# A change to a kernel

A Trainium2 kernel in raw Bass. Each change is traced through the code before it is run; then its result is given, and at the end why.

## The inputs

From the reference program:

~~~python
D_MODEL = 1024
BATCH = 1
SEQ = 256
DEPTH = 1
DEC_BATCH = 1
DEC_SEQ = 1024
PAST_LEN = 128
GLA_HEADS = 4
GLA_DK = D_MODEL // 8
GLA_DV = D_MODEL // 4
GLA_QK_W = GLA_HEADS * GLA_DK
GLA_V_W = GLA_HEADS * GLA_DV
GLA_RANK = 16
GLA_TAU = 16.0
GLA_CHUNK = 64
DILATED_GROUPS = ((128, 1), (512, 4), (2048, 16))
N_GROUPS = len(DILATED_GROUPS)
ATT_HEADS = 4
ATT_HD = 128
ATT_W = N_GROUPS * ATT_HEADS * ATT_HD
ATT_OUT_W = ATT_HEADS * ATT_HD
ATT_QBLOCK = 64
NEG_INF = -1e30
D_FF = 4 * D_MODEL
PLE_DIM = 256
RMS_EPS = 1e-6
IN_SIZES = (GLA_QK_W, GLA_QK_W, GLA_V_W, GLA_V_W, GLA_RANK, GLA_RANK,
            ATT_W, ATT_W, ATT_W, D_MODEL, D_MODEL)
D_IN = sum(IN_SIZES)
kernel_name = "hybrid_gla_dilated_attn_encoder"
_drawn_inputs = setup_inputs
def setup_inputs(seed: int = 0) -> dict:
    key = jax.random.key(seed)
    ks = jax.random.split(key, 24)
    f32 = jnp.float32
    def nrm(k, shape, scale):
        return jax.random.normal(k, shape, f32) * scale
    def gain(k, shape):
        return 1.0 + 0.05 * jax.random.normal(k, shape, f32)
    return {
        "x_prompt": nrm(ks[0], (BATCH, SEQ, D_MODEL), 1.0),
        "x_sample": nrm(ks[1], (DEC_BATCH, DEC_SEQ, D_MODEL), 1.0),
        "p_prompt": nrm(ks[2], (DEPTH, BATCH, SEQ, PLE_DIM), 1.0),
        "p_sample": nrm(ks[3], (DEPTH, DEC_BATCH, DEC_SEQ, PLE_DIM), 1.0),
        "norm_mix_g": gain(ks[4], (D_MODEL,)),
        "w_in": nrm(ks[5], (D_MODEL, D_IN), D_MODEL ** -0.5),
        "gla_wa2_f": nrm(ks[6], (GLA_RANK, GLA_QK_W), GLA_RANK ** -0.5),
        "gla_ba_f": nrm(ks[7], (GLA_QK_W,), 0.1),
        "gla_wa2_b": nrm(ks[8], (GLA_RANK, GLA_QK_W), GLA_RANK ** -0.5),
        "gla_ba_b": nrm(ks[9], (GLA_QK_W,), 0.1),
        "gla_norm_g": gain(ks[10], (GLA_DV,)),
        "attn_qnorm_g": gain(ks[11], (N_GROUPS, ATT_HD)),
        "attn_knorm_g": gain(ks[12], (N_GROUPS, ATT_HD)),
        "w_branch_a": nrm(ks[13], (GLA_V_W, D_MODEL), GLA_V_W ** -0.5),
        "w_branch_b": nrm(ks[14], (ATT_OUT_W, D_MODEL), ATT_OUT_W ** -0.5),
        "w_out": nrm(ks[15], (D_MODEL, D_MODEL), D_MODEL ** -0.5),
        "norm_mlp_g": gain(ks[16], (D_MODEL,)),
        "w_mlp1": nrm(ks[17], (D_MODEL, D_FF), D_MODEL ** -0.5),
        "w_mlp2": nrm(ks[18], (D_FF, D_MODEL), D_FF ** -0.5),
        "norm_ple_g": gain(ks[19], (D_MODEL,)),
        "w_ple_gate": nrm(ks[20], (D_MODEL, D_MODEL), D_MODEL ** -0.5),
        "w_ple_proj": nrm(ks[21], (PLE_DIM, D_MODEL), PLE_DIM ** -0.5),
    }
def setup_inputs(seed=0):
    import zlib
    import numpy as np
    out = dict(_drawn_inputs(seed))
    spreads = {}
    factors = {'gla_ba_f': 5.698,
     'gla_ba_b': 5.756,
     'gla_norm_g': 3.433,
     'attn_qnorm_g': 8.0,
     'attn_knorm_g': 8.0,
     'norm_ple_g': 26.935}
    for name, (base, spread) in spreads.items():
        noise = np.random.default_rng([zlib.crc32(name.encode()), seed]).standard_normal(out[name].shape)
        drawn = base * np.exp(spread * noise) if base else spread * noise
        out[name] = __import__('jax').numpy.asarray(drawn.astype(out[name].dtype))
    for name, factor in factors.items():
        out[name] = (out[name] * factor).astype(out[name].dtype)
    return out
~~~

## The kernel

This version passes the check below. Parts that the changes do not touch are left out, as marked.

~~~python
from contextlib import ExitStack
import concourse.bass as bass
from concourse import mybir
ALU = mybir.AluOpType
ACT = mybir.ActivationFunctionType
F32 = mybir.dt.float32
FR = mybir.dt.float32r
U8 = mybir.dt.uint8
I32 = mybir.dt.int32
P = 128
MAP_BYTES = 212832
EPS = 1e-6
# ... lines 13 to 16 left out
    def value(self):
        self.n += 1
        return self.base + self.n + 1
    def enter(self, i, per):
        self.before, self.per, self.n = self.n, per, 0
# ... lines 22 to 25 left out
def encoder(nc, a, out_p, out_s):
    D = a["x_sample"].shape[2]
    TS, TP = a["x_sample"].shape[1], a["x_prompt"].shape[1]
    T = TS + TP
    KT = D // P
# ... lines 31 to 64 left out
        for (t0, s0), (t1, s1) in zip(STEPS_AT, STEPS_AT[1:]):
# ... lines 66 to 69 left out
    assert steps_to(TICKS) == 24 * SLOTS
    LATEST = {(4, 0): 131, (6, 0): 203}
    def evacuation_ticks():
        at = {}
        for q in range(3 * SLOTS):
            t, c = divmod(q, 3)
            tick = max(tick_of(24 * t + 8 * c + 7) + 1, LATEST.get((t, c), 0), max(at, default=0) + 1)
            at[tick] = (t, c)
        return at
    EVACUATED = evacuation_ticks()
    SPLIT = {{2: 60, 4: 106, 6: 178, 8: 245}.get(t, tick_of(24 * t) + 1): t for t in range(SLOTS)}
    with ExitStack() as ctx:
        first = {}
        def sem(name, start=1):
            s = ctx.enter_context(nc.semaphore(name))
            first[s] = start
            return s
        base = (nc.sbuf_base + 31) // 32 * 32
        ctx.enter_context(nc.sbuf_tensor("whole_map", [P, MAP_BYTES // 4], F32))
        ROW = T * 4
        O_HLO = KT * ROW
        O_WHI = 2 * KT * ROW
        O_WLO = O_WHI + 8192
        O_RAW = O_WLO + 8192
        O_WORK = O_RAW + 4096
        O_SMALL = O_WORK + 18 * ROW
        def at(name, shape, dt, off):
            return nc.alloc_sbuf_tensor_at(name, shape, dt, offset=base + off)
        act_hi = at("act_hi", [P, KT, T], FR, 0)
        act_lo = at("act_lo", [P, KT, T], FR, O_HLO)
        w_hi = at("w_hi", [P, 2, 1024], FR, O_WHI)
        w_lo = at("w_lo", [P, 2, 1024], FR, O_WLO)
        w_raw = at("w_raw", [P, 1024], F32, O_RAW)
        work = at("work", [P, 18, T], F32, O_WORK)
        z = work[:, 0:6, :]
        ar = work[:, 6:18, :]
        x_in = at("x_in", [P, NT, 1024], F32, O_WORK)
        val_hi = [at(f"val_hi{b}", [P, KT, COLS], FR, O_WORK + r * ROW) for b, r in enumerate((10, 1))]
# ... lines 108 to 113 stand in the diff
        sq_parts = at("sq_parts", [P, 2, T], FR, O_WORK + 6 * ROW)
        oq_parts = at("oq_parts", [P, T], FR, O_WORK + 12 * ROW)
        ob_hi = at("ob_hi", [P, 4, T], FR, O_WORK)
        ob_lo = at("ob_lo", [P, 4, T], FR, O_WORK + 4 * ROW)
        merged = work[:, 8:16, :]
        xres = work[:, 0:8, :]
        p_hi = at("p_hi", [P, 2, T], FR, 0)
        stage = at("stage", [P, 16, T], F32, 0)
        p_lo = at("p_lo", [P, 2, T], FR, O_WORK + 16 * ROW)
        x_pieces = at("x_pieces", [P, 16, 4, 320], FR, 0)
        x_m4 = at("x_m4", [P, 4, 2, 2, 320], FR, O_WORK + 8 * ROW)
        x_m2 = at("x_m2", [P, 4, 2, 2, 320], FR, O_WORK + 12 * ROW)
        x_pieces_f = at("x_pieces_f", [P, 16, 4, 320], F32, 0)
        x_m4_f = at("x_m4_f", [P, 4, 2, 2, 320], F32, O_WORK + 8 * ROW)
        work_r = at("work_r", [P, 18, T], FR, O_WORK)
        raw_1 = at("raw_1", [P, 1024], F32, O_WHI)
        ring = [at(f"ring{r}", [P, 2, 512], FR, off) for r, off in enumerate((O_WLO, O_WHI + 4096, O_WLO + 4096))]
        ring_f = [at(f"ring_f{r}", [P, 512], F32, off + 2048) for r, off in enumerate((O_WLO, O_WHI + 4096, O_WLO + 4096))]
        def half_row(r, half):
            return work[:, r, 640 * half:640 * half + 640]
        KEPT = ([half_row(16, 0), half_row(16, 1), half_row(17, 0), half_row(17, 1)],
                [half_row(0, 1), half_row(2, 1), half_row(1, 0), half_row(3, 0)])
        T_ROWS = {5: half_row(4, 1), 6: half_row(6, 1), 4: half_row(5, 0)}
        T_ROWS_LAST = {5: KEPT[0][0], 6: KEPT[0][1], 4: KEPT[0][3]}
        op_tiles = [at("op0", [P, 8, 640], FR, O_WORK + 8 * ROW)[:], at("op1", [P, 8, 640], FR, O_WORK + 12 * ROW)[:],
                    at("op2", [P, 8, T], FR, 0)[:, :, 640:T], at("op3", [P, 8, T], FR, 8 * ROW)[:, :, 640:T]]
        op_tiles_f = [at("op0_f", [P, 8, 640], F32, O_WORK + 8 * ROW)[:], at("op1_f", [P, 8, 640], F32, O_WORK + 12 * ROW)[:],
                      at("op2_f", [P, 8, T], F32, 0)[:, :, 640:T], at("op3_f", [P, 8, T], F32, 8 * ROW)[:, :, 640:T]]
        w2_raw = at("w2_raw", [P, 4, 4, 4, 320], F32, 0)
        gate_first = at("gate_first", [P, 4, 512], F32, O_WORK + 14 * ROW)
        pos = [O_SMALL]
        def small(name, shape, dt=F32):
            size = 1
            for s in shape[1:]:
                size *= s
            size *= 1 if dt == U8 else 4
            t = at(name, shape, dt, pos[0])
            pos[0] += (size + 31) // 32 * 32
# ... lines 152 to 198 left out
        bank = [banks[:, i, :] for i in range(8)]
# ... lines 200 to 209 left out
        xn_d = dram("normed_x_scratch", [(KT - 1) * P, T])
# ... lines 211 to 233 left out
        pool_own, dve_own, act_own = sem("pool_own"), sem("dve_own"), sem("act_own")
# ... lines 235 to 246 left out
        x_sumsq, x_r, x_norm, x_tr, x_high, x_low = (
            sem("x_sumsq", 0), sem("x_r", 0), sem("x_norm", 0), sem("x_tr", 0), sem("x_high", 0), sem("x_low", 0))
# ... lines 249 to 254 left out
        prt_done, prt_read, pv_done, o_read = sem("prt_done"), sem("prt_read"), sem("pv_done"), sem("o_read")
        stt_done, stt_read, stat_stored = sem("stt_done"), sem("stt_read"), sem("stat_stored", 16)
        cst_loaded, cexp_in, cexp_out, cw_ready = sem("cst_loaded", 0), sem("cexp_in"), sem("cexp_out"), sem("cw_ready")
        cw_stored, wb_loaded, ob_ready, ob_stored = sem("cw_stored", 16), sem("wb_loaded", 0), sem("ob_ready"), sem("ob_stored", 0)
        gate_stored = sem("gate_stored", 16)
        row_stored = [sem(f"row_stored{j}", 0) for j in range(REST)]
        carry_ready = sem("carry_ready")
        head_loaded = sem("head_loaded", 0)
        lr_high = sem("lr_high", 0)
        wa2_zero, wa2_high, wa2_split = sem("wa2_zero", 0), sem("wa2_high"), sem("wa2_split")
        lr_done, y_read, prep_a, prep_d = sem("lr_done"), sem("y_read"), sem("prep_a"), sem("prep_d")
        pre_done, kdn_ready, a_ready = sem("pre_done"), sem("kdn_ready"), sem("a_ready")
        u_done, s_ready, o_done, go_copied, go_added = (
            sem("u_done"), sem("s_ready"), sem("o_done"), sem("go_copied"), sem("go_added"))
        osq_sum, osq_ready, oss_done, gate_ready, head_done, oa_stored = (
            sem("osq_sum"), sem("osq_ready"), sem("oss_done"), sem("gate_ready"), sem("head_done"), sem("oa_stored", 16))
        ob_loaded, oa_loaded = sem("ob_loaded", 0), sem("oa_loaded", 0)
        c_high, c_low = sem("c_high"), sem("c_low")
        g_loaded, g_sig = sem("g_loaded", 0), sem("g_sig")
        m_done =sem("m_done")
        m_high, m_low = sem("m_high"), sem("m_low")
        xn_loaded = [sem("xn_loaded0", 0), sem("xn_loaded1", 0)]
        xt_made, xt_stored = sem("xt_made", 0), sem("xt_stored", 0)
        x1_sq, x1_acc, x1_ss, n_ln, n_r, c_copied, op_sum = (
            sem("x1_sq"), sem("x1_acc"), sem("x1_ss"), sem("n_ln"), sem("n_r"), sem("c_copied"), sem("op_sum"))
        root_read = sem("root_read")
        pp_mul, w_scaled, sq_ple, acc_ple = sem("pp_mul"), sem("w_scaled"), sem("sq_ple"), sem("acc_ple")
        first_loaded = sem("first_loaded", 0)
        val_high, val_low, val_done, val_evac = x_high, x_low, x_tr, x_sumsq
        VAL_EVAC = 7
        X_GROUPS = ((0, 2), (2, 4), (4, 8), (8, NT))
        def x_part(q):
            return q + 1 + (1 if q < 1 else 2 if q < KT else 4)
        def value_part(j):
            return 4 * KT + j + 3
        FIRST_PART = (1, 3, KT + 3, KT + 4)
        def x_turned(q):
            return q + 1 + sum(q >= at for at in (KT, KT, 2 * KT, 2 * KT + 5, 3 * KT, 3 * KT + 5))
        def value_done(i):
            return i + 1 + (KT, KT, 2 * KT, 2 * KT + 5, 3 * KT, 3 * KT + 5, 4 * KT)[min(i, 6)]
        def copies_to(q):
            return q - q // KT - (1 if q % KT == KT - 1 else 0) + 1
        COPIES = copies_to(4 * KT - 1)
        ROOT_MADE, XN_STORED = COPIES + 1, 16 * COPIES
# ... lines 299 to 306 stand in the diff
        t_sum = sem("t_sum")
        op_stored = {1: row_stored[0], 2: row_stored[1], 3: ob_loaded, 4: oa_loaded, 5: head_loaded, 6: cst_loaded, 7: wb_loaded}
        STORED = {1: 16, 2: 16, 3: 64, 4: 16 * KT, 5: 64 * H, 6: 64 * H, 7: 48 * H}
        op_loaded, op_high, op_low = [stat_stored, cw_stored, gate_stored, oa_stored], sem("op_high"), sem("op_low")
        OP_LOADED = (16 + 128 * H, 16 + 16 * H, 16 + 48 * H, 16 + 32 * H)
        even_loaded, odd1_loaded, odd0_loaded = (
            x_loaded[0:2], x_loaded[2:4], x_loaded[4:6])
        LOADED, a21_loaded = 16, x_loaded[9]
        vw_sum, vw_high, vw_low = sem("vw_sum"), sem("vw_high"), sem("vw_low")
        v_done, v_evac, u2_added = sem("v_done"), sem("v_evac"), sem("u2_added")
        sw_sum, sw_high, sw_low = sem("sw_sum"), sem("sw_high"), sem("sw_low")
        sp_done, s_copied, s_evac, s_final, s_square = (
            sem("sp_done"), sem("s_copied"), sem("s_evac"), sem("s_final"), sem("s_square"))
        raw_loaded = [sem("raw_loaded0", 0), sem("raw_loaded1", 0)]
        x1_stored = [sem(f"x1_stored{k}", 0) for k in range(2)]
        x1_back = [g_loaded, xn_loaded[0], xn_loaded[1], ob_stored]
        VAL_STORED = 16 * VBLOCKS * NT // 5
        X1_BACK = (VAL_STORED + 32 * KT, VAL_STORED + 16 * KT, VAL_STORED + 16 * KT, 16 * H)
        p_loaded, p_tr, p_high, p_low = sem("p_loaded", 0), sem("p_tr"), sem("p_high"), sem("p_low")
        val_loaded = [raw_loaded, [first_loaded, first_loaded]]
        RAW_LOADED, FIRST_LOADED, X1_STORED = 16 * ((VBLOCKS + 1) // 2), 32 * (VBLOCKS // 2), (VAL_STORED, 0)
        xt_moved, ROOT_STORED = p_loaded, VAL_STORED + 16
        XT_FIRST_LOADED, XT_FIRST_STORED = ROOT_STORED + 80, ROOT_STORED + 144
        XT_LOADED, XT_STORED = XT_FIRST_STORED + 48, XT_FIRST_STORED + 96
        val_stored = [p_loaded, xn_loaded[0], xn_loaded[1], g_loaded, x1_stored[0]]
        pg_sig, pp_done, y_ready, yt_done, yt_read, y_stored = (
           sem("pg_sig"), sem("pp_done"), sem("y_ready"), sem("yt_done"), sem("yt_read"),
            (row_stored[2], g_mix_loaded))
        Y_STORED = 16
        last_read, last_stored = g_turned, x_loaded[6:9]
        def seqs(row):
            return row[:, 0:TS], row[:, TS:T]
        def queries(row, g, b):
            s, p = seqs(row)
            if g == 0:
                return s[:, P * b:P * b + P] if b < 8 else p[:, P * (b - 8):P * (b - 7)]
            if g == 1:
                if b < 8:
# ... lines 345 to 349 left out
        def window(g, b):
            if g == 0:
                ln, l0 = (TS, P * b) if b < 8 else (TP, P * (b - 8))
            elif g == 1 and b < 8:
# ... lines 354 to 429 left out
        T_BLOCK, BSTEP = 11, 5
# ... lines 431 to 444 left out
        T_GLA, GSTEP = 328, 6
# ... lines 446 to 448 left out
        def states_to(j):
            return sum(i not in ENDS[d] for i in range(j) for d in range(2))
        def state_at(d, j):
            return states_to(j) + (1 if d and j not in ENDS[0] else 0)
        def outputs_to(j):
            return j + sum(i not in BEGINS[1] for i in range(j))
# ... lines 455 to 478 left out
        def sums_of(g):
            i, q, m = product(g)
            return 5 * i + sum(len(weight_parts(product(7 * i + r)[2])) == 2 for r in range(q + 1))
        def unsplit(g):
            return g < 7 and product(g)[2] in (1, 7, 6)
        def splits(g):
            return g + 1 - sum(unsplit(r) for r in range(min(g + 1, 7)))
# ... lines 486 to 591 left out
        PRIMED = [s for s, start in first.items() if start == 1 and s is not primed]
        first[primed] = 2
        def store_chunk(queue, i, c):
            t0, tw = CHUNKS[c]
            src = staging(i).rearrange("p (n d) -> p n d", d=P)
            cols = slice(ROWS_P[i] * P, ROWS_P[i] * P + P)
            to, d0 = (y_s, t0) if t0 < TS else (y_p, t0 - TS)
            queue.dma_start(to[d0:d0 + tw, :].rearrange("(n p) d -> p n d", p=P)[:, :, cols],
                            src[:, t0 // P:(t0 + tw) // P, :]).then_inc(last_stored[c], 16)
        @block.sync
        def _(sp):
            def load(n, src, width=1024, first=False):
                if not first:
                    sp.wait_ge(w_split, n + 1)
                    sp.sem_inc(sp_passed, 1)
                sp.dma_start(w_raw[:, 0:width].rearrange("p (k n) -> p k n", n=src.shape[2]), src).then_inc(w_loaded, 16)
            def load_values(b):
                c = C_AV + COLS * b if b < 3 else C_GV + COLS * (b - 3)
                if b == 1:
                    sp.wait_ge(x_tr, x_turned(4 * KT - 1))
                    sp.sem_inc(sp_passed, 1)
                elif b > 1:
                    sp.wait_ge(val_done, value_done(NT * (b - 1) - 1))
                    sp.sem_inc(sp_passed, 1)
                for e in range(2):
                    k = slice(HALF_K * e, HALF_K * e + HALF_K)
                    sp.dma_start(val_raw[b % 2][:, k, :], w_in[:, k, c:c + COLS]).then_inc(val_loaded[b % 2][e], 16)
            for t in range(NT):
                src, row = (x_s, t * P) if t < TS // P else (x_p, t * P - TS)
                sp.dma_start(x_in[:, t, :], src[row:row + P, :]).then_inc(x_loaded[t], 16)
                if t == X_GROUPS[0][1] - 1:
                    load_values(0)
            for dst, name in ((g_mlp, "norm_mlp_g"), (g_ple, "norm_ple_g"), (g_gla, "gla_norm_g")):
                sp.dma_start(dst[:], a[name].rearrange("(k p) -> p k", p=P)).then_inc(const_dma, 16)
            sp.dma_start(g_q[:], a["attn_qnorm_g"].rearrange("g p -> p g")).then_inc(const_dma, 16)
            sp.dma_start(g_k[:], a["attn_knorm_g"].rearrange("g p -> p g")).then_inc(const_dma, 16)
            sp.wait_ge(primed, 2)
            def store_turned(q):
                if q % KT == KT - 1:
                    return
                src, dst = turned_copy(q)
                sp.wait_ge(xt_made, copies_to(q))
                sp.sem_inc(sp_passed, 1)
                sp.dma_start(dst, src).then_inc(xt_stored, 16)
            for q in range(2 * KT + 4):
                store_turned(q)
            for h in range(H):
                n = N_HEAD + h * SLOTS
                cols = []
                for g in range(3):
                    cols += [C_AK + g * H * P + h * P, C_AQ + g * H * P + h * P]
                gates = [C_GATE + j * P + h * (3 * P) for j in range(3)]
                cols += [C_GK + h * DK, C_GQ + h * DK, gates[0], gates[1], C_GG + h * DV, C_GG + P + h * DV, gates[2]]
                for t, c in enumerate(cols):
                    load(n + t, w_in[:, :, c:c + P])
                    if h == 0 and t == 0:
                        for q in range(2 * KT + 4, 3 * KT + 4):
                            store_turned(q)
                        load_values(1)
                        for q in range(3 * KT + 4, 4 * KT):
                            store_turned(q)
                    if h == 0 and t == 2:
                        for b in range(2, VBLOCKS):
                            load_values(b)
            for j in range(REST):
                c = C_GATE + (3 * H + j) * P
                load(N_REST + j, w_in[:, :, c:c + P])
            with sp.Fori(0, KT) as j:
                load(N_C1 + 2 * j, w_a[:, :, bass.ds(j * P, P)])
                load(N_C1 + 1 + 2 * j, w_b[:, :, bass.ds(j * P, P)], 512)
            with sp.Fori(0, KT) as j:
                load(N_C2 + j, w_o[:, :, bass.ds(j * P, P)])
            for i in range(PAIRS):
                for m in (1, 0):
                    if i:
                        sp.wait_ge(sw_sum, sums_of(7 * i - 1) + 1)
                    elif m:
                        sp.wait_ge(w_split, N_D + 1)
                    else:
                        sp.wait_ge(mm_done, slab_chunks(N_D) + 1)
                    sp.sem_inc(sp_passed, 1)
                    sp.dma_start((w_raw if m else raw_1)[:].rearrange("p (k n) -> p k n", n=P),
                                 w_1[:, :, (2 * i + m) * P:(2 * i + m + 1) * P]).then_inc(raw_loaded[m], 16)
# ... lines 675 to 735 left out
        def _(pool):
# ... lines 737 to 788 left out
            def load_v(h, g):
# ... lines 790 to 796 left out
                elif g == 1:
# ... lines 798 to 970 left out
            pool.wait_ge(xt_made, ROOT_MADE)
            pool.wait_ge(xt_stored, XN_STORED)
# ... lines 973 to 980 left out
            for k in range(4):
                pool.dma_start(work[:, k, :], xn_d[k * P:k * P + P, :]).then_inc(xt_moved, 16)
# ... lines 983 to 988 left out
            for k in range(4):
                pool.wait_ge(xt_made, ROOT_MADE + k + 1)
# ... lines 991 to 994 left out
            for k in range(4, KT - 1):
                pool.dma_start(work[:, k - 4, :], xn_d[k * P:k * P + P, :]).then_inc(xt_moved, 16)
            for k in range(4, KT - 1):
                pool.wait_ge(xt_made, ROOT_MADE + k + 1)
# ... lines 999 to 1127 left out
        def _(pe):
# ... lines 1129 to 1149 left out
            def transposed_x(c, k0, k1):
                for k in range(k0, k1):
# ... lines 1152 to 1156 left out
                    if q >= 5:
                        pe.wait_ge(x_low, x_part(q - 5))
                        pe.wait_ge(xt_made, copies_to(q - 5))
# ... lines 1160 to 1163 left out
            def low_rank(c, k0, k1):
                if c == 0 or k0 == 0:
                    pe.wait_ge(x_low, x_part((c + 2) * KT - 1))
# ... lines 1167 to 1185 left out
            def values_product(i, k):
                blk, tile = divmod(i, NT)
                out, tok = bank[value_bank(i)][:], slice(tile * P, tile * P + P)
                if blk == 0 and i >= FIRST_TILES:
                    pe.wait_ge(x_low, x_part(KT * group_of(tile) + k))
# ... lines 1191 to 1198 left out
            def values_tile(i):
                if 3 <= i < NT:
                    pe.wait_ge(val_evac, VAL_EVAC + i - 3 + 1)
                elif i >= NT + 5:
                    pe.wait_ge(val_evac, VAL_EVAC + i - 4)
                elif i == NT:
                    pe.wait_ge(xt_made, ROOT_MADE - 1)
                for k in range(KT):
                    values_product(i, k)
            def first_highs(k):
                pe.wait_ge(x_high, x_part(k))
# ... lines 1210 to 1214 left out
            def first_lows(k):
                pe.wait_ge(x_low, x_part(k))
# ... lines 1217 to 1254 left out
            def unit_steps(h, g, tau):
# ... lines 1256 to 1300 left out
                b, at_ = divmod(tau - T_BLOCK - 1, BSTEP)
                if at_ == 0 and 1 <= b < BLK + 2:
# ... lines 1303 to 1311 left out
            def gla_steps(h, tick):
# ... lines 1313 to 1349 left out
                j, at_ = divmod(tick - T_GLA, GSTEP)
# ... lines 1351 to 1353 left out
                if at_ == 1:
# ... lines 1355 to 1370 left out
                    elif j > 5:
# ... lines 1372 to 1437 left out
            def s_product(g):
# ... lines 1439 to 1445 left out
                elif g >= 4:
# ... lines 1447 to 1465 left out
                elif i == 0:
# ... lines 1467 to 1498 left out
            def v_product(h):
# ... lines 1500 to 1507 left out
                elif kg == GROUPS and m in (6, 3):
                    pe.wait_ge(v_evac, gate_evac({6: 1, 3: 5}[m], p))
                elif h >= 4:
# ... lines 1511 to 1547 left out
            def transposed_y(i, c):
# ... lines 1549 to 1552 left out
                elif i < KT - 1:
                    pe.wait_ge(yt_read, 3 * (i - 1) + c + 2)
                elif c == 2:
# ... lines 1556 to 1561 left out
                n = N_P0 + i // 4
                for c in range(3):
                    if i % 4 == 0 and c == 0:
                        pe.wait_ge(w_split, n + 2)
                    if 3 * i + c < 5:
                        pe.wait_ge(p_low, 6 if 3 * i + c else 5)
                    else:
                        pe.wait_ge(pp_mul, 3 * i + c - 5 + 2)
                    steps(w_slot(n), c, 0, 2, 2, p_hi, p_lo, out=bank[p_bank(i, c)][:, 0:CHUNKS[c][1]],
                          column=lambda k: 4 * k + i % 4).then_inc(pp_done, 1)
                    if i == KT - 1:
                        transposed_y(i - 1, c)
                if 0 < i < KT - 1:
                    for c in range(3):
                        transposed_y(i - 1, c)
            for c in range(3):
                transposed_y(KT - 1, c)
        @block.scalar
        def _(act):
            A = nc.scalar.activation
            own = Chain()
            def split_high(n, slot, width=1024):
                act.wait_ge(w_loaded, 16 * n + 32)
                act.wait_ge(mm_done, slab_chunks(n - 1) + 1)
                A(w_hi[:, slot, 0:width], w_raw[:, 0:width], ACT.Copy).then_inc(w_high, 1)
            def chunk_done(n, c):
                act.wait_ge(mm_done, slab_chunks(n) + c + 2)
            lr = w_raw[:].rearrange("p (k n) -> p k n", n=P)
            act.dma_start(pr[0:KT, 0, 0:P], a["norm_mix_g"].rearrange("(k p) -> k p", p=P)).then_inc(g_mix_loaded, 16)
            act.dma_start(lr[:, :, 32:64], w_in[:, :, C_LR:C_LR + 2 * RANK]).then_inc(w_loaded, 32)
            done = []
            def squares(t, before):
                act.wait_ge(x_loaded[t], 16)
                if before:
                    act.wait_ge(x_sumsq, before)
                A(x_sq[:], x_in[:, t, :], ACT.Square, accum_out=ssx[:, t:t + 1]).then_inc(x_sumsq, 1)
            def x_highs(c, k0, k1):
                t0, tw = X_GROUPS[c][0] * P, (X_GROUPS[c][1] - X_GROUPS[c][0]) * P
                for k in range(k0, k1):
                    q = c * KT + k
                    act.wait_ge(x_tr, x_turned(q))
                    A(act_hi[:, k, t0:t0 + tw], bank[3 + q % 5][:, 0:tw], ACT.Copy, scale=g_mix[:, k:k + 1]
# ... lines 1604 to 1609 stand in the diff
                act.wait_ge(val_loaded[0][q // 2], 16)
                k = slice(2 * q, 2 * q + 2)
                A(val_hi[0][:, k, :], val_raw[0][:, k, :], ACT.Copy).then_inc(val_high, 1)
            def values_out(i):
                act.wait_ge(val_done, value_done(i))
                if i == 0:
                    act.wait_ge(x_sumsq, 7)
                    act.wait_ge(x_sumsq_d, 3)
                if i >= 5:
                    act.wait_ge(val_stored[i % 5], 16 * (i // 5))
                A(val_out[:, i % 5, :], bank[value_bank(i)][:], ACT.Copy).then_inc(val_evac, 1)
            squares(0, 0)
            squares(1, 1)
            act.wait_ge(g_turned, 1)
            A(g_mix[:], bank[0][:, 0:KT], ACT.Copy).then_inc(g_turned, 1)
            act.wait_ge(g_turned, 2)
            first_high(0)
            x_highs(0, 0, 1)
            first_high(1)
            x_highs(0, 1, KT)
            first_high(2)
            squares(2, 2)
            squares(3, 3)
            first_high(3)
            squares(4, 4)
            x_highs(1, 0, 5)
            squares(6, 5)
            x_highs(1, 5, KT)
            squares(8, 6)
            for i in range(2):
                values_out(i)
            values_out(2)
            x_highs(2, 0, 5)
            act.wait_ge(primed, 2)
            act.wait_ge(w_zero, 2)
            act.wait_ge(w_loaded, 32)
            A(w_hi[:, 0, :], w_raw[:], ACT.Copy).then_inc(w_high, 1)
            values_out(3)
# ... lines 1648 to 1651 left out
            A(w_hi[:, 1, :], w_raw[:], ACT.Copy).then_inc(w_high, 1)
# ... lines 1653 to 1661 left out
            for c, (t0, tw) in enumerate(CHUNKS):
# ... lines 1663 to 1665 left out
                A(ar[0:32, 2, t0:t0 + tw], bank[1 + c][32:64, 0:tw], ACT.Copy).then_inc(lr_high, 1)
                act.wait_ge(x_norm, 8 + c + 1)
                for r0 in (0, 64):
                    A(lowrank[r0:r0 + 32, t0:t0 + tw], ar[0:32, 3, t0:t0 + tw], ACT.Copy).then_inc(lr_high, 1)
            act.wait_ge(evac, 4)
            act.wait_ge(const_dve, 2)
            def unit_steps(h, g, tau):
# ... lines 1673 to 1688 left out
                if tau in t_cp:
# ... lines 1690 to 1692 left out
                    A(sq_parts[64 * e:64 * e + 32, 0, :], ar[0:32, SQ_ROW[e], :], ACT.Copy).then_inc(sq_ready, 1)
# ... lines 1694 to 1703 left out
                b, at_ = divmod(tau - T_BLOCK - 2, BSTEP)
                if at_ == 0 and 0 <= b < BLK:
# ... lines 1706 to 1709 left out
                b, at_ = divmod(tau - T_BLOCK - 2 - BSTEP, BSTEP)
                if at_ == 0 and 0 <= b < BLK:
# ... lines 1712 to 1715 left out
                    A(prt[:, b % 2, 0:w_], bank[5][:, 0:w_], ACT.Copy).then_inc(prt_read, 1)
            def gla_steps(h, tick):
                t_y, t_exp, t_ln = (T_Y, T_EXP, T_LN) if h else (T_Y_0, T_EXP_0, T_LN_0)
                if (h == 0 and tick == T_WA2_0) or (h + 1 < H and tick == T_WA2):
# ... lines 1720 to 1722 left out
                    for d, raw in enumerate((wa2_raw[32:64, :], wa2_raw[64:96, :])):
                        A(wa2[32:64, d, :], raw, ACT.Copy)
                        A(wa2[64:96, d, :], raw, ACT.Copy).then_inc(wa2_high, 1)
# ... lines 1726 to 1740 left out
                if tick in t_exp:
                    d = t_exp.index(tick)
                    b = ar[:, B_ROW[d], :] if h else B_0[d]
                    A(b, b, ACT.Exp, scale=-1.0).then_inc(act_own, 1)
                    act.wait_ge(act_own, own.value())
# ... lines 1746 to 1756 left out
                def decayed(j):
# ... lines 1758 to 1761 left out
                    A(kdn[:, j % 2, d0:d1, :], bank[3][:, (2 + d0) * P:(2 + d1) * P].rearrange("p (d s) -> p d s", s=P), ACT.Copy
# ... lines 1763 to 1770 left out
                if tick == T_OUT + 12:
                    act.wait_ge(oss_done, 3 * h + 4)
                    for c, (t0, tw) in enumerate(CHUNKS):
                        A(ar[:, 10, t0:t0 + tw], bank[3 + c][:, 0:tw], ACT.Ln, bias=eps[:], scale=1.0 / DV).then_inc(act_own, 1)
                        act.wait_ge(act_own, own.value())
# ... lines 1776 to 1778 left out
                j, at_ = divmod(tick - T_GLA, GSTEP)
                if 0 <= j < NT and at_ == 3 and j + 2 < NT:
                    decayed(j + 1)
                j, at_ = divmod(tick - T_GLA - 3, GSTEP)
                if 0 <= j < 5 and at_ == 0:
# ... lines 1784 to 1787 left out
                    for d, tile in ((0, j), (1, NT - 1 - j)):
# ... lines 1789 to 1791 left out
                        A(o_gla[:, :, tile * P:tile * P + P], bank[6 + d][:, 0:DV].rearrange("p (v t) -> p v t", v=2),
                          ACT.Copy).then_inc(go_copied, 1)
            def row_free(h, t):
                if t == 0:
                    act.wait_ge(o_done, OUTPUTS * h + 1)
                elif t == 1:
# ... lines 1798 to 1800 left out
                elif t < 4:
# ... lines 1802 to 1804 left out
                elif t < 6:
                    act.wait_ge(scores_done, 30 * h + 11)
                elif t < 8:
                    act.wait_ge(scores_done, 30 * h + 21)
                elif t == 8:
                    act.wait_ge(sq_low, 6 * h + 7)
                elif t == 9:
                    act.wait_ge(pv_done, 30 * h + 31)
                elif t == 10:
                    act.wait_ge(ob_ready, h + 2)
                elif t == 11:
# ... lines 1816 to 1818 left out
            for h in range(H):
                for tick in range(TICKS + 1):
                    if tick in EVACUATED:
# ... lines 1822 to 1830 left out
                        A(dst, src, ACT.Copy, scale=DK ** -0.5 if t == 6 else 1.0).then_inc(evac, 1)
# ... lines 1832 to 1846 left out
            for j in range(REST):
# ... lines 1848 to 1850 left out
                for c, (t0, tw) in enumerate(CHUNKS):
# ... lines 1852 to 1854 left out
                    A(REST_ROWS[j][:, t0:t0 + tw], bank[c][:, 0:tw], ACT.Copy).then_inc(evac, 1)
                    if j == REST - 1:
                        if c == 0:
                            act.wait_ge(oa_loaded, 16 * KT)
                        for k in range(KT):
                            A(act_hi[:, k, t0:t0 + tw], merged[:, k, t0:t0 + tw], ACT.Copy).then_inc(c_high, 1)
                if j == REST - 2:
                    act.wait_ge(ob_loaded, 64)
                    for k in range(4):
                        if k == 0:
                            act.wait_ge(xt_moved, XT_STORED)
                        A(ob_hi[:, k, :], work[:, 4 + k, :], ACT.Copy).then_inc(c_high, 1)
            def merged_high(c, k):
                t0, tw = CHUNKS[c]
                act.wait_ge(m_done, 3 * k + c + 2)
                A(act_hi[:, k, t0:t0 + tw], merged[:, k, t0:t0 + tw], ACT.Copy).then_inc(m_high, 1)
# ... lines 1871 to 1897 left out
            def piece_high(m, a):
# ... lines 1899 to 1906 left out
                A(x_operand(m, a)[0], src, ACT.Copy).then_inc(xs_high, 1)
            def weight_high(g):
# ... lines 1909 to 1911 left out
                if len(parts) == 1:
# ... lines 1913 to 1915 left out
                    A(w[:, 0, :].rearrange("p (a n) -> p a n", n=P), raw_part(*parts[0]), ACT.Copy).then_inc(sw_high, 1)
                else:
                    act.wait_ge(sw_sum, sums_of(g) + 1)
                    A(w[:, 0, :], ring_f[(g + 1) % 3][:], ACT.Copy).then_inc(sw_high, 1)
            def scaled(k, c0, c1):
                dst = x_next[:] if k == KT - 1 else work[:, k, :]
                A(dst[:, c0:c1], work[:, k, c0:c1], ACT.Copy, scale=g_mlp[:, k:k + 1]).then_inc(h_ready, 1)
# ... lines 1923 to 1945 left out
            for c, (t0, tw) in enumerate(CHUNKS):
                act.wait_ge(mm_done, slab_chunks(N_D - 1) + c + 2)
                A(work[:, KT - 1, t0:t0 + tw], bank[c][:, 0:tw], ACT.Copy).then_inc(evac, 1)
# ... lines 1949 to 1956 left out
            def kept_copy(g):
# ... lines 1958 to 1967 left out
                A(kept(i, name).rearrange("p (j n) -> p j n", j=2), banks[:, 2 * (g % 4):2 * (g % 4) + 2, 0:320], ACT.Copy
# ... lines 1969 to 1975 left out
            def v_weight_high(h):
# ... lines 1977 to 1996 left out
                A(w[:, 0, :].rearrange("p (a n) -> p a n", n=P), src, ACT.Copy).then_inc(vw_high, 1)
            def op_high_made(o, q):
                act.wait_ge(op_loaded[OP_SLOT[o]], OP_LOADED[OP_SLOT[o]] + 16 * op_turn(o))
                A(op_high_part(o, q), op_raw_part(o, q), ACT.Copy).then_inc(op_high, 1)
# ... lines 2001 to 2032 left out
            def p_high_part(i):
                act.wait_ge(p_tr, i + 2)
                A(p_hi[:].rearrange("p a t -> p (a t)")[:, 512 * i:512 * i + 512], bank[i][:], ACT.Copy).then_inc(p_high, 1)
# ... lines 2036 to 2048 left out
            def weights_scaled(e, upper):
# ... lines 2050 to 2054 left out
                for f in range(4):
                    w = w2_raw[:, f, 2 * upper:2 * upper + 2, e, 0:2 * P]
                    A(w, w, ACT.Copy, scale=g_ple[:, 4 * e + f:4 * e + f + 1]).then_inc(w_scaled, 1)
            def first_scaled():
                act.wait_ge(first_loaded, FIRST_LOADED + 16)
                for f in range(4):
                    w = gate_first[:, f, :]
                    A(w, w, ACT.Copy, scale=g_ple[:, 4 + f:4 + f + 1]).then_inc(w_scaled, 1)
            def gate_high_made(o, q):
# ... lines 2064 to 2067 left out
                elif m == 2:
                    act.wait_ge(v_evac, second_at(GROUPS - 1, 4, 2 * q + 1) + 2)
                    act.wait_ge(v_done, 4 * (o - 3) + 5)
                elif m == 3:
# ... lines 2072 to 2076 left out
                A(op_high_part(o, q), gate_operand(o, q), ACT.Copy).then_inc(op_high, 1)
            def gate_copied(h):
# ... lines 2079 to 2083 left out
                A(dst.rearrange("p (j n) -> p j n", j=2), banks[:, 2 * p:2 * p + 2, 0:320], ACT.Copy).then_inc(c_copied, 1)
# ... lines 2085 to 2089 left out
            for h in range(GATES):
# ... lines 2091 to 2109 left out
                elif q < 2 and o < 7 * GROUPS:
                    op_high_made(o, q)
                elif q < 2 and o < 7 * GROUPS + 7 and o != 33:
# ... lines 2113 to 2152 left out
            def y_out(i, c):
                t0, tw = CHUNKS[c]
                act.wait_ge(yt_done, 3 * i + c + 2)
                A(staging(i)[:, t0:t0 + tw], bank[y_bank(i, c)][:, 0:tw], ACT.Copy).then_inc(yt_read, 1)
            for i in range(KT - 1):
                if i == 1:
                    gate_sigmoid(14)
                    gate_sigmoid(15)
                for c in range(3):
                    y_out(i, c)
            for c in range(1, 3):
                y_out(KT - 1, c)
                act.wait_ge(yt_read, 3 * (KT - 1) + c + 1)
                store_chunk(nc.scalar, KT - 1, c)
        @block.vector
        def _(dve):
            v_ = nc.vector
            own = Chain()
            def split_low(n, slot, width=1024):
                dve.wait_ge(w_high, n + 2)
                v_.tensor_tensor(w_lo[:, slot, 0:width], w_raw[:, 0:width], w_hi[:, slot, 0:width].bitcast(F32),
                                 ALU.subtract).then_inc(w_split, 1)
            def chunk_done(n, c):
                dve.wait_ge(mm_done, slab_chunks(n) + c + 2)
            lr = w_raw[:].rearrange("p (k n) -> p k n", n=P)
            v_.memset(lr[:, :, 0:32], 0.0).then_inc(w_zero, 1)
            v_.memset(lr[:, :, 64:P], 0.0).then_inc(w_zero, 1)
            def squares(t, before):
                dve.wait_ge(x_loaded[t], 16)
                if before:
                    dve.wait_ge(x_sumsq_d, before)
                v_.tensor_tensor_reduce(out=x_sq2[:], in0=x_in[:, t, :], in1=x_in[:, t, :], scale=1.0, scalar=0.0,
                                        op0=ALU.mult, op1=ALU.add, accum_out=ssx[:, t:t + 1]).then_inc(x_sumsq_d, 1)
            def normed_x(g):
                dve.wait_ge(x_r, g + 1)
                for t in (2 * g, 2 * g + 1):
                    v_.tensor_scalar(x_in[:, t, :], x_in[:, t, :], rx[:, t:t + 1], None, ALU.mult).then_inc(x_norm, 1)
            def x_lows(c, k0, k1):
                t0, tw = X_GROUPS[c][0] * P, (X_GROUPS[c][1] - X_GROUPS[c][0]) * P
                for k in range(k0, k1):
                    q = c * KT + k
                    dve.wait_ge(x_high, x_part(q))
# ... lines 2195 to 2206 stand in the diff
                k = slice(2 * q, 2 * q + 2)
                v_.tensor_tensor(val_lo[0][:, k, :], val_raw[0][:, k, :], val_hi[0][:, k, :].bitcast(F32),
                                 ALU.subtract).then_inc(val_low, 1)
            def values_low(b, e):
                dve.wait_ge(val_high, value_part(2 * b + e))
                k = slice(HALF_K * e, HALF_K * e + HALF_K)
                v_.tensor_tensor(val_lo[b % 2][:, k, :], val_raw[b % 2][:, k, :], val_hi[b % 2][:, k, :].bitcast(F32),
                                 ALU.subtract).then_inc(val_low, 1)
            normed_x(0)
            first_low(0)
            x_lows(0, 0, 1)
            first_low(1)
            x_lows(0, 1, KT)
            first_low(2)
            normed_x(1)
            first_low(3)
            squares(5, 0)
            x_lows(1, 0, 5)
            squares(7, 1)
            x_lows(1, 5, KT)
            normed_x(2)
            normed_x(3)
            squares(9, 2)
            x_lows(2, 0, 5)
            dve.wait_ge(primed, 2)
            lr_w = w_hi[:, 0, :].rearrange("p (k n) -> p k n", n=P)
# ... lines 2233 to 2239 stand in the diff
            x_lows(3, 5, KT)
            values_low(1, 0)
            values_low(1, 1)
            v_.memset(bias_b[:], 1.0).then_inc(dve_own, 1)
            dve.wait_ge(dve_own, own.value())
            v_.tensor_copy(ones_r[:], bias_b[:]).then_inc(dve_own, 1)
            dve.wait_ge(dve_own, own.value())
            dve.wait_ge(const_dma, 80)
            v_.tensor_scalar(g_k[:], g_k[:], -(P ** -0.5), None, ALU.mult).then_inc(const_dve, 1)
            for c, (t0, tw) in enumerate(CHUNKS):
                dve.wait_ge(lr_high, 3 * c + 1)
                if c == 0:
                    dve.wait_ge(x_sumsq_d, 3)
                v_.tensor_tensor(ar[0:32, 3, t0:t0 + tw], bank[1 + c][0:32, 0:tw], ar[0:32, 2, t0:t0 + tw], ALU.add
                                 ).then_inc(x_norm, 1)
                dve.wait_ge(lr_high, 3 * c + 3)
                v_.tensor_tensor(lowrank[32:64, t0:t0 + tw], ar[0:32, 3, t0:t0 + tw], lowrank[0:32, t0:t0 + tw].bitcast(F32),
                                 ALU.subtract).then_inc(evac, 1)
            def unit_steps(h, g, tau):
                u = 3 * h + g
                kz, qz = (z[:, 3 * (g % 2) + i, :] for i in range(2))
                t_sq, t_fold, t_cp, t_low, t_ss, t_r, t_norm = UNIT_TICKS if g else UNIT_TICKS_0 if h else UNIT_TICKS_FIRST
                for i in range(4):
                    if tau != t_fold[i]:
                        continue
                    e = i // 2
                    if i % 2 == 0:
                        dve.wait_ge(sq_made, 2 * u + e + 2)
                        v_.tensor_tensor(ar[0:64, SQ_ROW[e], :], ar[0:64, SQ_ROW[e], :], ar[64:P, SQ_ROW[e], :], ALU.add).then_inc(sq_folded, 1)
                        dve.wait_ge(sq_folded, 4 * u + 2 * e + 2)
                        continue
                    v_.tensor_tensor(ar[0:32, SQ_ROW[e], :], ar[0:32, SQ_ROW[e], :], ar[32:64, SQ_ROW[e], :], ALU.add).then_inc(sq_folded, 1)
                    dve.wait_ge(sq_folded, 4 * u + 2 * e + 3)
                if tau in t_low:
                    e = t_low.index(tau)
                    dve.wait_ge(sq_ready, 2 * u + e + 2)
                    v_.tensor_tensor(sq_parts[64 * e + 32:64 * e + 64, 0, :], ar[0:32, SQ_ROW[e], :],
                                     sq_parts[64 * e:64 * e + 32, 0, :].bitcast(F32), ALU.subtract).then_inc(sq_low, 1)
# ... lines 2278 to 2288 left out
                b, at_ = divmod(tau - T_BLOCK - 1, BSTEP)
                if at_ == 0 and 0 <= b < BLK:
# ... lines 2291 to 2309 left out
                b, at_ = divmod(tau - T_BLOCK - 2 - 2 * BSTEP, BSTEP)
                if at_ == 0 and 0 <= b < BLK:
# ... lines 2312 to 2331 left out
            def gla_steps(h, tick):
# ... lines 2333 to 2456 left out
                j, at_ = divmod(tick - T_GLA, GSTEP)
                if 0 <= j < NT:
                    if at_ == 1:
# ... lines 2460 to 2474 left out
                    if at_ == 4 and j + 1 < NT:
                        masked(j + 1)
                j, at_ = divmod(tick - T_GLA - 3, GSTEP)
                if 5 <= j < NT and at_ == 0:
# ... lines 2479 to 2489 left out
            v_.reciprocal(ssx[:], rx[:]).then_inc(xt_made, 1)
# ... lines 2491 to 2512 left out
            def rescaled_x(k):
                row = work[:, k % 4, :]
                v_.tensor_tensor(row, row, r_bc[:], ALU.mult).then_inc(xt_made, 1)
# ... lines 2516 to 2688 left out
            def turned_sum(i, q):
# ... lines 2690 to 2696 left out
                elif i and m != 7:
# ... lines 2698 to 2700 left out
                elif m == 7:
                    ins = v_.tensor_tensor(b12, b22, b12, ALU.subtract)
                elif m == 6:
# ... lines 2704 to 2749 left out
            def v_weight_low(h):
# ... lines 2751 to 2756 left out
                elif w2_kept(kg, m):
# ... lines 2758 to 2765 left out
            def v_evacuated(h):
# ... lines 2767 to 2783 left out
                elif kg:
# ... lines 2785 to 2795 left out
            for g in range(PRODUCTS + 1):
# ... lines 2797 to 2811 left out
                elif g < 11:
# ... lines 2813 to 2841 left out
            def gate_sums(i):
# ... lines 2843 to 2851 left out
                elif i in (1, 3):
                    gate_sum(raw, raw, x_pair(0, q, 0), ALU.add, i)
                elif m == 7:
                    dve.wait_ge(v_done, second_at(GROUPS, 2, 3) + 2)
                    gate_sum(raw, x_pair(4, q, 1), x_pair(0, q, 1), ALU.subtract)
                elif i in (6, 8):
# ... lines 2858 to 2860 left out
                elif i in (7, 9):
# ... lines 2862 to 2980 left out
~~~

## The check

Each version is built for the chip and then run in the instruction-level simulator with its race detector on. The run must end, and the outputs must be finite and agree with the reference within bounds. A version can fail by a data race, a semaphore race, a deadlock, NaN or inf, wrong values, a read of memory that it has not written, or a refusal by the build. The simulator fills memory that was never written with NaN and refuses most reads of bytes that still belong to an earlier tile.

## Change 1, to the kernel above

~~~diff
--- before.py
+++ after.py
@@ -108,6 +108,7 @@
         val_lo = [at(f"val_lo{b}", [P, KT, COLS], FR, O_WORK + r * ROW + 16384) for b, r in enumerate((10, 1))]
         val_raw = [at(f"val_raw{b}", [P, KT, COLS], F32, O_WORK + r * ROW + 16384) for b, r in enumerate((10, 1))]
         xt_ring = at("xt_ring", [P, 2048], F32, O_WORK + 10 * ROW + 32768)
+        xt_first = at("xt_first", [P, 4096], F32, O_WORK)
         val_out = at("val_out", [P, 5, COLS], F32, O_WORK + 8 * ROW)
         x_sq = at("x_sq", [P, 1024], F32, O_WORK + 8 * ROW)
         x_sq2 = at("x_sq2", [P, 1024], F32, O_WORK + 9 * ROW)
@@ -299,8 +300,16 @@
         def turned_copy(q):
             c, k = divmod(q, KT)
             t0, tw = X_GROUPS[c][0] * P, (X_GROUPS[c][1] - X_GROUPS[c][0]) * P
-            at_ = (k * tw) % 2048
-            return xt_ring[:, at_:at_ + tw], xn_d[k * P:k * P + P, t0:t0 + tw]
+            at_ = k * tw
+            if c == 0:
+                staged = xt_ring[:, at_:at_ + tw]
+            elif c == 1:
+                staged = xt_first[:, at_:at_ + tw]
+            elif c == 2:
+                staged = xt_first[:, 2048 + at_:2048 + at_ + tw] if k < 4 else xt_ring[:, at_ - 2048:at_ - 2048 + tw]
+            else:
+                staged = xt_first[:, at_:at_ + tw] if k < 5 else xt_ring[:, at_ + 256:at_ + 256 + tw]
+            return staged, xn_d[k * P:k * P + P, t0:t0 + tw]
         def group_of(tile):
             return sum(tile >= t1 for _, t1 in X_GROUPS)
         h_ready, xs_sum, xs_high, xs_low = sem("h_ready"), sem("xs_sum"), sem("xs_high"), sem("xs_low")
@@ -1604,6 +1613,8 @@
                       ).then_inc(x_high, 1)
             def values_high(b, e):
                 act.wait_ge(val_loaded[b % 2][e], (16, 32)[b % 2] * (b // 2 + 1))
+                if b == 1:
+                    act.wait_ge(xt_stored, 16 * copies_to(3 * KT - 1))
                 k = slice(HALF_K * e, HALF_K * e + HALF_K)
                 A(val_hi[b % 2][:, k, :], val_raw[b % 2][:, k, :], ACT.Copy).then_inc(val_high, 1)
             def first_high(q):
@@ -2195,12 +2206,13 @@
                     v_.scalar_tensor_tensor(out=act_lo[:, k, t0:t0 + tw], in0=bank[3 + q % 5][:, 0:tw],
                                             scalar=g_mix[:, k:k + 1], in1=act_hi[:, k, t0:t0 + tw].bitcast(F32),
                                             op0=ALU.mult, op1=ALU.subtract).then_inc(x_low, 1)
-                    if k < KT - 1 and q != 2 * KT + 4:
+                    if k < KT - 1:
                         copied(q)
             def copied(q):
                 c, k = divmod(q, KT)
                 dst, _ = turned_copy(q)
-                dve.wait_ge(xt_stored, 16 * (copies_to(c * KT - 1) if c else 0) + (64 if c == 2 and k >= 4 else 0))
+                if c >= 2:
+                    dve.wait_ge(xt_stored, 16 * copies_to((c - 1) * KT - 1))
                 v_.tensor_copy(dst, bank[3 + q % 5][:, 0:(X_GROUPS[c][1] - X_GROUPS[c][0]) * P]).then_inc(xt_made, 1)
             def first_low(q):
                 dve.wait_ge(val_high, FIRST_PART[q])
@@ -2233,7 +2245,6 @@
             dve.wait_ge(w_high, 2)
             v_.tensor_tensor(lr_w[:, :, 64:96], lr[:, :, 32:64], lr_w[:, :, 32:64].bitcast(F32), ALU.subtract
                              ).then_inc(w_split, 1)
-            copied(2 * KT + 4)
             x_lows(2, 5, KT)
             x_lows(3, 0, 5)
             split_low(1, 1)
~~~

### Trace

1. Hunks in order.
- Hunk 1 adds `xt_first`, [P, 4096] F32 at `O_WORK` (16384 bytes, no new space).
- Hunk 2: `turned_copy(q)` picks `xt_ring` or `xt_first` by group c and index k.
- Hunk 3: `values_high` for b == 1 also waits on `xt_stored`.
- Hunk 4: `x_lows` no longer skips q = 20. `copied` waits only for c >= 2, for the stores of group c-2 and earlier.
- Hunk 5 drops the separate `copied(2 * KT + 4)`.

2. Sizes. T = 1280, so ROW = 5120 bytes, KT = 8 and NT = 10. Groups c = 0..3 have tw = 256, 256, 512, 256. `COLS` is 512 (ATT_W 1536 over three blocks). Relative to `O_WORK`:
- `x_in` tile t is at bytes 4096t..4096t+4096.
- `xt_first` is 0..16384, that is `x_in` tiles 0..3.
- `val_hi[1]` is 5120..21504, and `val_raw[1]` is 21504..37888.
- `xt_ring` is 83968..92160.

3. Staging slots, in floats.
- c=0: ring 0..1792.
- c=1: first 0..1792.
- c=2: k=0..3 in first 2048..4096, and k=4..6 in ring 0..1536.
- c=3: k=0..4 in first 0..1280. k=5 has at_ = 1280, so ring 1536..1792. k=6 is ring 1792..2048.

All are in bounds. k=7 is never copied or stored. Source and destination widths agree, since `tw` is used on both sides.

4. Does `xt_first` overwrite `x_in` still being read? Group 1 copies land in tiles 0 and 1. `copied(8)` follows the `x_low` of q=8, whose `x_high` wait follows `act.wait_ge(x_tr, x_turned(8))`. The Trainium skill says TensorE matmuls start and complete in program order, so group 0's transposes are done. Squares and `normed_x` on tiles 0 and 1 precede those transposes. Group 2 goes to floats 2048..4096, which are tiles 2 and 3. By q=16 group 1's transposes are done in the same way. This closes on `act.wait_ge(x_tr, x_turned(q))`.

5. Is moving `copied(20)` safe? Copies are still made in the order q = ..., 19, 20, 21, so `copies_to` stays right: `copies_to(20)` = 20 - 2 - 0 + 1 = 19. The copy reads bank 3 + 20 % 5 = 3. PE reuses that bank at q = 25 after `pe.wait_ge(xt_made, copies_to(q - 5))`, which is 19. The copy now comes before the DVE's `wait_ge(primed, 2)`. The old `copied(8)` already depended on stores that SP issues after its own primed wait, so no new circular dependence arises.

6. What do the new waits count? For c=2 the value is 16 * `copies_to(7)`. `copies_to(7)` = 7 - 0 - 1 + 1 = 7, so the wait is 112. For c=3, `copies_to(15)` = 15 - 1 - 1 + 1 = 14, so the wait is 224. For `values_high(1, e)`, `copies_to(23)` = 23 - 2 - 1 + 1 = 21, so the wait is 336. The totals match the number of stores in groups 0, 0..1 and 0..2.

7. Which increments can bring `xt_stored` to 112? Every store does `sp.dma_start(dst, src).then_inc(xt_stored, 16)`, and SP's only wait per store is `sp.wait_ge(xt_made, copies_to(q))`. SP never waits for a previous store to complete.
- Before the change, `copied(8)` waited for all 7 group 0 stores before the first group 1 copy raised `xt_made` to 8. At each wait no later store could have been issued, so 112 meant exactly those seven. The old extra 64 at c=2, k>=4 likewise held back `copied(20)` until all 18 issued stores were complete.
- Now group 1's copies wait for nothing on `xt_stored`. When DVE reaches `copied(16)`, `xt_made` is 14, so SP may have issued q=8..14 as well. Fourteen stores then share one semaphore, with 224 possible units. Six full group 0 stores (96) plus 16 units from group 1's DMAs make 112 while a group 0 store is still reading the ring.

8. Could the common SP queue make the order safe? The Trainium skill on DMA says the 16 SDMA engines finish independently and nothing orders DMAs across them. It also says two DMAs in flight on one semaphore can satisfy a wait before the earlier has fully landed, so each in-flight slot needs its own semaphore. The surrounding code follows this: `x_loaded[t]` is one semaphore per tile, `val_stored[i % 5]` one per slot, and the two halves sharing `first_loaded` are both awaited at 32. The printed lines supply no ordering that rescues the 112 wait.

9. What does the loose wait protect? `copied(20)` writes ring 0..512, read by the stores of q=0 and q=1. With no more than 112 demanded, those reads are not proved complete, so a data race lies behind the ambiguous count. It comes four copies later than `copied(16)`, whose wait is already ambiguous although its own destination is fresh.

10. Do c=3 and `values_high` share the fault? At `copied(24)` the wait is 224, while group 2's stores q=16..22 may be in flight. It guards floats 0..1280 of `xt_first`, which group 1's stores read. At `values_high(1, 0)` SP has issued q=0..27 before `load_values(1)`, so at least 25 stores share the semaphore against a wait of 336. `val_hi[1]` starts at float 1280, so it misses group 3's first 0..1280 exactly and needs only groups 1 and 2 to be finished. The region is right, but the count is ambiguous in the same way.

11. Deadlock? `values_high(1, e)` needs 21 stores. SP issues q=0..19, then q=20..27 after the first `load`, all before `load_values(1)`, which ACT awaits anyway. The load's `w_split` wait depends on the low-rank split, which follows `x_lows(2, 0, 5)`. DVE needs 112 there from stores q=0..6, issued before that load. No cycle shows.

12. Weighing. Layout, copy order and progress all hold. The earliest fault is the `xt_stored` wait of 112 at `copied(16)`, which increments of group 0 or group 1 stores can meet; the waits of 224 and 336 repeat it. It is structural, whereas an actual overlap on the ring or `val_hi[1]` depends on timing. The forecast is a semaphore race, with a data race on the staging bytes second. A pass remains possible only if the detector treats stores from one queue as completing in order.

Verdict before the run: it fails with a semaphore race (chance of passing: 14 in 100).

### Result

The version failed with a semaphore race.

~~~text
SemaphoreRace: DVE (I-21357) waits for semaphore $208 xt_stored >= 112, which can be met by SP (I-161) (incremented it to 16), SP (I-164) (incremented it to 32), SP (I-167) (incremented it to 48), SP (I-170) (incremented it to 64), SP (I-173) (incremented it to 80), SP (I-176) (incremented it to 96), SP (I-179) (incremented it to 112) and also by SP (I-182) (incremented it to 128), SP (I-185) (incremented it to 144), SP (I-188) (incremented it to 160), SP (I-191) (incremented it to 176), SP (I-194) (incremented it to 192), SP (I-197) (incremented it to 208), SP (I-200) (incremented it to 224): on hardware the wait may pass after either.
~~~

## Trying a fix

Step 7 found it: DVE's 112 on xt_stored at copied(16) counts SP (I-161) to (I-179), while (I-182) to (I-200) are group 1's stores. Step 10's 224 and 336 match. SP must see each group landed before storing the next; one wait in store_turned covers all three.

~~~diff
--- before.py
+++ after.py
@@ -640,4 +640,6 @@
                     return
                 src, dst = turned_copy(q)
+                if q and q % KT == 0:
+                    sp.wait_ge(xt_stored, 16 * copies_to(q - 1))
                 sp.wait_ge(xt_made, copies_to(q))
                 sp.sem_inc(sp_passed, 1)
~~~

SP waits for 112, 224 and 336 before q=8, 16 and 24, so later increments are ordered after every increment that the DVE and ACT waits count. DVE's early copies stay free of store waits. Each awaited group is already issued and its copies need no later store, so no cycle shows. The remaining risk is a data race on x_in or val_hi[1] that the first message hid, or a left-out user of xt_stored. Chance of passing: 86 in 100.

The patched version passed the check.

The pass confirms that the waits for 112, 224 and 336 are no longer ambiguous; the patched version was not run on a chip. It cures the fault: DVE still makes group 1's copies without waiting for stores. Given up is the overlap of one group's stores with the next group's. "SP must see each group landed before storing the next" is too strong: one semaphore per group, if the kernel can spare them, would also do.

## Why change 1 failed

The DMA page of the Trainium skill gives the basis: the engines finish independently, so two DMAs in flight on one semaphore can fill a count early. A later increment is harmless when it is ordered after the wait, or after the increments that the wait counted. Before the change, `copied(8)` supplied that order: no group 1 store could be issued until all of group 0's had landed.

A chip could be harmed (not run): `copied(20)` overwrites ring floats 0..512, which stores q = 0 and 1 may still be reading: one DMA engine can lag on them while the other fifteen bring the count to 112 with later stores. `copied(16)` itself writes floats those stores do not read.

The trace in hindsight. The forecast was right, and step 7 decided it.

Step 7 has one false sentence: "At each wait no later store could have been issued". In the old code `copied(9)` waited for 112 again, and store q = 8 could already be in flight. Only each threshold's first wait met no later store; the repeats asked for a value already reached.

The counts recompute: 19 copies up to q = 20; 14, 21 and 25 stores; and waits for 112, 224 and 336.

The result settles the doubt in step 12 about stores from one queue: the detector does not take them as completing in order. The overlap in step 9 and the later waits in step 10 were not reached by the message. The patched version keeps all three thresholds and orders the next group's stores after each, and no further fault showed in its run. Step 11 rests partly on left-out slab numbers.

To carry over. When a change relaxes a wait on a semaphore shared by many DMA stores, count every store that can be issued before that wait has passed. If the threshold is below that total, later stores can meet it, unless they are issued only after the counted ones have landed.
